# A change to a kernel

A Trainium2 kernel in raw Bass. Each change is traced through the code before it is run; then its result is given, and at the end why.

## The inputs

From the reference program:

~~~python
D_MODEL = 1024
BATCH = 1
SEQ = 512
DEPTH = 2
DEC_BATCH = 8
DEC_SEQ = 16
PAST_LEN = 256
CHUNK = 64
N_HEADS = 8
HEAD_DIM = 64
ATT_W = N_HEADS * HEAD_DIM
IDX_HEADS = 4
IDX_DIM = 64
TOPK_MAX = 256
CONV_W = 512
CONV_K = 3
D_FF = 2816
Q_BLOCK = 64
ROPE_THETA = 10000.0
EPS = 1e-6
NEG = -1e30
IDX_SCALE = (IDX_DIM ** -0.5) * (IDX_HEADS ** -0.5)
IN_SIZES = (ATT_W, ATT_W, ATT_W, IDX_HEADS * IDX_DIM, IDX_DIM, IDX_HEADS, CONV_W, CONV_W, CONV_W, 2 * D_MODEL)
W_IN_COLS = sum(IN_SIZES)
kernel_name = 'dsa_shortconv_macaron_stream_step'
_drawn_inputs = setup_inputs
def setup_inputs(seed: int = 0) -> dict:
    key = jax.random.key(seed)
    ks = jax.random.split(key, 20)
    f = jnp.float32
    def w(k, shape, fan_in):
        return jax.random.normal(k, shape, f) * (fan_in ** -0.5)
    def gain(k, shape):
        return 1.0 + 0.01 * jax.random.normal(k, shape, f)
    return {
        'x_prompt': jax.random.normal(ks[0], (BATCH, SEQ, D_MODEL), f),
        'x_sample': jax.random.normal(ks[1], (DEC_BATCH, DEC_SEQ, D_MODEL), f),
        'cache_k': jax.random.normal(ks[2], (DEPTH, DEC_BATCH, PAST_LEN, N_HEADS, HEAD_DIM), f),
        'cache_v': jax.random.normal(ks[3], (DEPTH, DEC_BATCH, PAST_LEN, N_HEADS, HEAD_DIM), f),
        'cache_kidx': jax.random.normal(ks[4], (DEPTH, DEC_BATCH, PAST_LEN, IDX_DIM), f),
        'state_conv': jax.random.normal(ks[5], (DEPTH, DEC_BATCH, CONV_K - 1, CONV_W), f),
        'ffn1_norm': gain(ks[6], (DEPTH, D_MODEL)),
        'ffn1_up': w(ks[7], (DEPTH, D_MODEL, 2 * D_FF), D_MODEL),
        'ffn1_down': w(ks[8], (DEPTH, D_FF, D_MODEL), D_FF),
        'mix_norm': gain(ks[9], (DEPTH, D_MODEL)),
        'w_in': w(ks[10], (DEPTH, D_MODEL, W_IN_COLS), D_MODEL),
        'conv_w': w(ks[11], (DEPTH, CONV_K, CONV_W), CONV_K),
        'w_branch': w(ks[12], (DEPTH, ATT_W + CONV_W, D_MODEL), ATT_W),
        'w_out': w(ks[13], (DEPTH, D_MODEL, D_MODEL), D_MODEL),
        'ffn2_norm': gain(ks[14], (DEPTH, D_MODEL)),
        'ffn2_up': w(ks[15], (DEPTH, D_MODEL, 2 * D_FF), D_MODEL),
        'ffn2_down': w(ks[16], (DEPTH, D_FF, D_MODEL), D_FF),
        'final_norm': gain(ks[17], (D_MODEL,)),
    }
def setup_inputs(seed=0):
    import zlib
    import numpy as np
    out = dict(_drawn_inputs(seed))
    spreads = {}
    factors = {'ffn1_norm': 4.025,
     'ffn2_norm': 51.784,
     'final_norm': 188.797,
     'mix_norm': 3.648,
     'cache_k': 3.185,
     'cache_v': 4.357}
    for name, (base, spread) in spreads.items():
        noise = np.random.default_rng([zlib.crc32(name.encode()), seed]).standard_normal(out[name].shape)
        drawn = base * np.exp(spread * noise) if base else spread * noise
        out[name] = __import__('jax').numpy.asarray(drawn.astype(out[name].dtype))
    for name, factor in factors.items():
        out[name] = (out[name] * factor).astype(out[name].dtype)
    return out
~~~

## The kernel

This version passes the check below. Parts that the changes do not touch are left out, as marked.

~~~python
from contextlib import ExitStack
import numpy as np
import concourse.bass as bass
from concourse import mybir
D_MODEL, SEQ, DEPTH, STREAMS, NEW, PAST = 1024, 512, 2, 8, 16, 256
HEADS, HD, ATT_W = 8, 64, 512
IDX_HEADS, CONV_W, D_FF = 4, 512, 2816
EPS = 1e-6
TOP_PROMPT = min(256, SEQ // 4)
TOP_STREAM = min(256, (PAST + NEW) // 4)
P = 128
T = SEQ + STREAMS * NEW
KEYS = PAST + NEW
HALF = T // 2
KB = D_MODEL // P
TT = T // P
# ... lines 17 to 39 left out
RESULTS = FFN2_RES + FFN_TILES
# ... lines 41 to 57 left out
ITEM_OF = [i for i, units in enumerate(ITEMS) for _ in units]
PROMPT_BEFORE = [sum(k == "prompt" for k, _, _ in ATT_UNITS[:u]) for u in range(NU)]
# ... lines 60 to 66 stand in the diff
for _i in range(LATE_CONV * KB):
# ... lines 68 to 70 left out
F = mybir.dt.float32
# ... lines 72 to 76 left out
def build(nc, wts, x_in, gains_in, cos_in, sin_in, ident_in, bmask_in, convw_in, state_in,
          kcache_in, vcache_in, kidx_in, y_out, k_out, v_out, ki_out, conv_out):
    ctx = ExitStack()
    with ctx:
# ... lines 81 to 83 left out
        def new(name, shape, dt=F):
            offset = spot[0]
            spot[0] += (int(np.prod(shape[1:])) * (2 if dt == B16 else 4) + 31) // 32 * 32
            assert spot[0] <= nc.sbuf_usable_end, (name, spot[0] - nc.sbuf_usable_end)
            return at(name, shape, dt, offset), offset
        x, _ = new("x", [P, KB, T])
        h_hi, _ = new("h_hi", [P, KB, T], R)
        h_lo, _ = new("h_lo", [P, KB, T], R)
# ... lines 92 to 104 left out
        m_lo, _ = new("m_lo", [P, KB, T], R)
# ... lines 106 to 116 left out
        cos_t, cos_at = new("cos_t", [P, T])
        sin_t, sin_at = new("sin_t", [P, T])
# ... lines 119 to 122 left out
        acc, acc_at = new("acc", [P, T])
# ... lines 124 to 136 left out
        tmp, _ = new("tmp", [P, 3, T])
# ... lines 138 to 161 left out
        s_mask, _ = new("s_mask", [P, KEYS], B16)
        bmask, _ = new("bmask", [P, P], B16)
        ident, _ = new("ident", [P, P])
        ident_b, _ = new("ident_b", [P, P], B16)
        spread, _ = new("spread", [P, 2, HEADS, NEW], B16)
        ones, _ = new("ones", [P, 1])
        gains, _ = new("gains", [P, (3 * DEPTH + 1) * KB])
        gain, _ = new("gain", [P, KB])
        convw, _ = new("convw", [P, CB, 3])
        state, _ = new("state", [P, CB, STREAMS, 2])
# ... lines 172 to 178 stand in the diff
        inv, _ = new("inv", [P, 4])
        zero = total[:, 3:4]
        waited, _ = new("waited", [P, 6])
        warm = waited[:, 4:5]
        lin = [ctx.enter_context(nc.psum_tensor(f"lin{i}", [P, 2, 512], F)) for i in range(2)]
        bank = ctx.enter_context(nc.psum_tensor("bank", [P, 4, 512], F))
        logit_banks = [bank[:, 0, :], bank[:, 1, :]]
        turn_banks = [bank[:, 2, :], lin[1][:, 1, :]]
        value_banks = [lin[1][:, 0, :]] + [bank[:, i, :] for i in range(4)]
        out_banks = [bank[:, 3, :], lin[1][:, 0, :]]
        left = [bank[:, 0, 0:HALF], bank[:, 3, 0:HALF]]
        middle = [bank[:, 1, 0:HALF], lin[0][:, 0, 0:HALF]]
# ... lines 191 to 196 stand in the diff
            def __init__(self, name, per_layer, ahead=0):
                self.sem = ctx.enter_context(nc.semaphore(name))
                self.per_layer, self.ahead = per_layer, ahead
            def count(self, L, k):
                return L * self.per_layer + (k + self.ahead)
# ... lines 202 to 208 left out
        evacuated = Signal("evacuated", RESULTS, 2)
# ... lines 210 to 225 left out
        T_summed = Signal("T_summed", 8)
        T_hi_done = Signal("T_hi_done", 8)
        T_ready = Signal("T_ready", 8)
# ... lines 229 to 235 left out
        h_hi_done = Signal("h_hi_done", 3 * KB, KB)
# ... lines 237 to 243 stand in the diff
        tables_scaled = Signal("tables_scaled", 2)
        r2_done = Signal("r2_done", 1)
# ... lines 246 to 251 stand in the diff
        roped = Signal("roped", 11)
# ... lines 253 to 304 left out
        ones_set = ctx.enter_context(nc.semaphore("ones_set"))
# ... lines 306 to 319 left out
        def _(sp):
# ... lines 321 to 333 left out
            def pair_free(L, q):
                sp.wait_ge(strip_ready["S3"].sem, strip_ready["S3"].count(L, q + 1))
                sp.wait_ge(sums_done["S4"].sem, sums_done["S4"].count(L, q + 1))
# ... lines 337 to 376 left out
        def _(pool):
# ... lines 378 to 416 left out
            def gate_conv(L, ct):
                pool.wait_ge(conv_step.sem, conv_step.count(L, 5 * ct + 5))
                pool.wait_ge(evacuated.sem, evacuated.count(L, CONV_RES + 3 * ct + 3))
                nc.gpsimd.tensor_tensor(tmp[:, 2, :], tmp[:, 0, :], tmp[:, 2, :], ALU.mult).then_inc(conv_gated.sem, 1)
# ... lines 421 to 486 left out
        def _(pe):
# ... lines 488 to 494 left out
            def linear(L, n, m, s, hi, lo, blocks=KB, before_last=None, out=None, after_block=None):
                out = res(s) if out is None else out
                pe.wait_ge(evacuated.sem, evacuated.count(L, m - 1))
# ... lines 498 to 505 left out
            def first_linear(L, n, m, p):
                s = n % 2
# ... lines 508 to 514 stand in the diff
                ins.then_inc(tile_done.sem, 1)
            def value_tile(L, j):
                n = MIX_AT + V_AT + j
                pe.wait_ge(lo_ready.sem, lo_ready.count(L, n + 1))
                for c in range(2):
                    w = [z[:, n % 2, c * ATT_W:(c + 1) * ATT_W] for z in (w_hi, w_lo)]
                    for t in range(TT):
                        tok = [z[:, 2 * j + c, t * P:(t + 1) * P] for z in (h_hi, h_lo)]
                        for i, (a, b) in enumerate(((0, 0), (0, 1), (1, 0))):
                            ins = nc.tensor.matmul(value_banks[t], tok[a], w[b], start=j == c == i == 0,
                                                   stop=2 * j + c == KB - 1 and i == 2)
# ... lines 526 to 540 stand in the diff
                def after_block():
                    if next(blocks) == SPREAD_AFTER:
                        spread_r(L, p)
                linear(L, n, m, n % 2, h_hi, h_lo, out=res(m % 2), after_block=after_block)
            def product(L, q, i, name):
                strip_ = {"M1": "A11", "M2": "A12", "M3": "S4", "M4": "A22", "M5": "S1", "M6": "S2", "M7": "S3"}[name]
# ... lines 547 to 561 left out
            def m1(L, q, i):
                if i >= 2:
                    pe.wait_ge(silu_done.sem, silu_done.count(L, hidden_of(q - 2) + 1))
                product(L, q, i, "M1")
            def m6(L, q, i):
                if i >= 2:
                    pe.wait_ge(c21_out.sem, c21_out.count(L, q - 1))
                product(L, q, i, "M6")
            def m5(L, q, i):
                if i >= 2:
                    pe.wait_ge(c12_out.sem, c12_out.count(L, q - 1))
                product(L, q, i, "M5")
# ... lines 574 to 579 left out
            def m2(L, q, i):
                pe.wait_ge(u1_kept.sem, u1_kept.count(L, q + 1))
                product(L, q, i, "M2")
            def m7(L, q, i):
                pe.wait_ge(u2_kept.sem, u2_kept.count(L, q + 1))
                product(L, q, i, "M7")
# ... lines 586 to 606 stand in the diff
                    m3(L, q + i - 1, i - 1)
                    m2(L, q + i, i)
                    m7(L, q + i, i)
                    m5(L, q + i, i)
# ... lines 611 to 633 left out
            def idx_unit(L, u):
# ... lines 635 to 638 left out
                rows = qi_both[:, h, (t - 1) * P:t * P]
# ... lines 640 to 652 left out
            def logits(L, u):
                kind, a, h = ATT_UNITS[u]
                if kind == "stream":
# ... lines 656 to 660 left out
                    rows = spread[:, a % 2, :, :].rearrange("p h t -> p (h t)")
# ... lines 662 to 667 left out
                else:
# ... lines 669 to 671 left out
                    rows = slice(a * P, (a + 1) * P)
# ... lines 673 to 721 left out
            def turn_rows(L, u):
                b = ATT_UNITS[u][1]
                pe.wait_ge(o_rows_out.sem, o_rows_out.count(L, b + 1))
                nc.tensor.transpose(out_banks[ITEM_OF[u] % 2][:, P:2 * P], o_rows[:, :],
                                    ident[:, :]).then_inc(o_rows_turned.sem, 1)
            pe.wait_ge(ones_set, 1)
            with pe.Fori(0, DEPTH) as L:
# ... lines 729 to 745 left out
                pe.wait_ge(evacuated.sem, evacuated.count(L, m - 1))
                for part_ in range(2):
# ... lines 748 to 752 left out
                        ins = passes(res(m % 2), n % 2, c, h_hi[:, b, :], h_lo[:, b, :], b == 0, b == KB - 1)
# ... lines 754 to 759 stand in the diff
                                              ident[64:64 + IDX_HEADS, 64:64 + IDX_HEADS])
# ... lines 761 to 767 left out
                pe.wait_ge(evacuated.sem, evacuated.count(L, m - 1))
# ... lines 769 to 775 left out
                pe.wait_ge(evacuated.sem, evacuated.count(L, m))
                for step in range(NU + 3):
# ... lines 778 to 781 left out
                    def piece(tile, c):
                        n, m = CONV_AT + EARLY_CONV + tile, CONV_RES + EARLY_CONV + tile
                        if c == 0:
                            pe.wait_ge(evacuated.sem, evacuated.count(L, m))
# ... lines 786 to 798 left out
                with pe.Fori(0, KB // 2) as jj:
                    pe.wait_ge(evacuated.sem, evacuated.count(L, GATE_RES))
                    for j2 in range(2):
                        for s in range(2):
                            if s:
                                pe.wait_ge(o_kept.sem, o_kept.count(L, NI))
                            pe.wait_ge(evacuated.sem, evacuated.count(L, GATE_RES - 1 + 2 * j2 + s + 4 * jj))
# ... lines 806 to 831 left out
        def _(act):
# ... lines 833 to 837 left out
            def norm_block(L, p, j):
                nc.scalar.activation(h_hi[:, j, :], x[:, j, :], ACT.Copy,
                                     scale=gain[:, j:j + 1]).then_inc(h_hi_done.sem, 1)
                if j:
                    act.wait_ge(acc_done.sem, acc_done.count(L, (p - 1) * KB + j))
# ... lines 843 to 849 stand in the diff
                    act.wait_ge(evacuated.sem, evacuated.count(L, m0 + j + 1))
# ... lines 851 to 868 left out
            def silus(L, q, i):
# ... lines 870 to 873 left out
                nc.scalar.activation(tmp[:, 0, HALF:T], tmp[:, 0, HALF:T], ACT.Silu).then_inc(silu_done.sem, 1)
            def keep_g(L, q, slot):
                act.wait_ge(g_made.sem, g_made.count(L, q + 1))
                nc.scalar.activation(g_hi[:, slot, :], tmp[:, 0, :], ACT.Copy).then_inc(g_hi_done.sem, 1)
            def hi_tokens(L, f, k):
                rows, cols = ((0, slice(0, HALF)), (1, slice(0, HALF)), (1, slice(HALF, T)))[k]
                nc.scalar.activation(h_hi[:, 4 * rows:4 * rows + 4, cols], h_scaled[rows][:, :, cols],
                                     ACT.Copy).then_inc(B_hi_done.sem, 1)
            def segment(L, f, g, q, n):
# ... lines 883 to 887 left out
                else:
                    act.wait_ge(sums_done["S1"].sem, sums_done["S1"].count(L, q + 1))
# ... lines 890 to 925 left out
            def ffn(L, f, n0, m0):
                q = f * NP
                for k in range(PLAIN):
# ... lines 929 to 931 left out
                    act.wait_ge(evacuated.sem, evacuated.count(L, m0 + 1 + 2 * k))
                    nc.scalar.activation(tmp[:, 1, :], tmp[:, 0, :], ACT.Silu).then_inc(silu_done.sem, 1)
                    if more:
                        split(L, n0 + 2 * k + 3)
# ... lines 936 to 942 stand in the diff
                n0, m0 = n0 + 2 * PLAIN, m0 + 2 * PLAIN
                for g in range(len(GROUPS)):
# ... lines 945 to 950 left out
                    else:
                        if f == 0:
                            act.wait_ge(strip_ready["S1"].sem, strip_ready["S1"].count(L, NP))
                            act.wait_ge(strip_ready["S4"].sem, strip_ready["S4"].count(L, NP))
                            act.dma_start(cos_t[:, :], cos_in).then_inc(tables_in.sem, 16)
                            act.dma_start(sin_t[:, :], sin_in).then_inc(tables_in.sem, 16)
                        closing(L, n0, m0, (1, 3)[f])
                    n0, m0 = n0 + KB, m0 + KB
            def relu(L, u):
# ... lines 960 to 963 left out
                nc.scalar.activation(prob[:, u % 2, 0:n], bank[:, u % 4, 0:n], ACT.Relu).then_inc(relu_done.sem, 1)
# ... lines 965 to 1046 left out
            with act.Fori(0, DEPTH) as L:
# ... lines 1048 to 1175 left out
                with act.Fori(0, KB // 2) as jj:
                    for j2 in range(2):
                        for s in range(2):
                            split(L, GATE_AT + 3 * j2 + s + 2, jj, 6)
                            act.wait_ge(evacuated.sem, evacuated.count(L, GATE_RES + 1 + 2 * j2 + s + 4 * jj))
                            nc.scalar.activation(tmp[:, s, :], tmp[:, s, :], ACT.Sigmoid).then_inc(gate_done.sem, 1)
                        split(L, GATE_AT + 3 * j2 + 4, jj, 6)
                        act.wait_ge(mixed.sem, mixed.count(L, 3 * j2 + 3 + 6 * jj))
                        nc.scalar.activation(m_hi[:, 2 * jj + j2, :], tmp[:, 2, :], ACT.Copy).then_inc(m_hi_done.sem, 1)
# ... lines 1185 to 1192 left out
        def _(dve):
            def leave(L, n, m, s, out, scaled_by, factor=None):
# ... lines 1195 to 1200 left out
                ins.then_inc(evacuated.sem, 1)
            def arm(norm):
                nc.vector.memset(acc[:, :], 0.0)
                nc.vector.tensor_copy(gain[:, :], gains[:, bass.ds(norm * KB, KB)]).then_inc(armed.sem, 1)
            def norm_block(L, p, j):
                dve.wait_ge(h_hi_done.sem, h_hi_done.count(L, (p - 1) * KB + j + 1))
                nc.vector.scalar_tensor_tensor(out=h_lo[:, j, :], in0=x[:, j, :], scalar=gain[:, j:j + 1],
                                               in1=h_hi[:, j, :].bitcast(F), op0=ALU.mult,
                                               op1=ALU.subtract).then_inc(h_ready.sem, 1)
                dve.wait_ge(sq_done.sem, sq_done.count(L, (p - 1) * KB + j + 1))
# ... lines 1211 to 1238 stand in the diff
                for j in range(KB):
                    dve.wait_ge(tile_done.sem, tile_done.count(L, n0 + j + 1))
                    nc.vector.scalar_tensor_tensor(out=halves(x[:, j, :]), in0=res((m0 + j) % 2), scalar=factor,
                                                   in1=halves(x[:, j, :]), op0=ALU.mult,
                                                   op1=ALU.add).then_inc(evacuated.sem, 1)
                    norm_block(L, p, j)
                reciprocal_root(L, p)
            def add_strips(L, q, i, name):
                raw_ = raw_pair[i % 2]
                if name == "S1":
                    sem, count = pairs_landed(L, q)
                    if q:
                        dve.wait_ge(strip_ready["S1"].sem, strip_ready["S1"].count(L, q))
                    dve.wait_ge(sem, count)
                    out, a, b, op = S1_sum[:, :], raw_[:, 2, :], raw_[:, 3, :], ALU.add
                elif name == "S2":
                    dve.wait_ge(sums_done["S1"].sem, sums_done["S1"].count(L, q + 1))
                    if q >= 2:
                        dve.wait_ge(strip_ready["S4"].sem, strip_ready["S4"].count(L, q if i == 0 else q - 1))
                    out, a, b, op = S2_sum[i % 2][:, :], S1_sum[:, :], raw_[:, 0, :], ALU.subtract
                elif name == "S3":
                    out, a, b, op = raw_[:, 2, :], raw_[:, 0, :], raw_[:, 2, :], ALU.subtract
                else:
                    dve.wait_ge(strip_ready["S2"].sem, strip_ready["S2"].count(L, q + 1))
                    out, a, b, op = S2_sum[i % 2][:, :], raw_[:, 1, :], S2_sum[i % 2][:, :], ALU.subtract
                nc.vector.tensor_tensor(out, a, b, op).then_inc(sums_done[name].sem, 1)
            def lo_strip(L, q, i, name):
                src = {"S1": S1_sum[:, :], "S2": S2_sum[i % 2][:, :], "S4": S2_sum[i % 2][:, :],
                       "S3": raw_pair[i % 2][:, 2, :]}[name]
                dve.wait_ge(strip_hi_done[name].sem, strip_hi_done[name].count(L, q + 1))
                nc.vector.tensor_tensor(strip_lo[name][:, :], src, strip_hi[name][:, :].bitcast(F),
                                        ALU.subtract).then_inc(strip_ready[name].sem, 1)
            def keep_u2(L, q, i):
# ... lines 1272 to 1275 left out
                nc.vector.tensor_tensor(u2[i % 2], middle[i % 2], u1[i % 2], ALU.add).then_inc(u2_kept.sem, 1)
            def keep_u3(L, q, i):
# ... lines 1278 to 1280 left out
                nc.vector.tensor_tensor(u3, middle[i % 2], u1[i % 2], ALU.add).then_inc(u3_kept.sem, 1)
            def c22(L, q, i):
# ... lines 1283 to 1286 left out
                nc.vector.tensor_tensor(tmp[:, 1, HALF:T], right[i % 2], u3, ALU.add).then_inc(c22_out.sem, 1)
            def c21(L, q, i):
                dve.wait_ge(product_done["M4"].sem, product_done["M4"].count(L, q + 1))
                nc.vector.tensor_tensor(tmp[:, 1, 0:HALF], middle[i % 2], u1[i % 2], ALU.add).then_inc(c21_out.sem, 1)
            def c12(L, q, i):
# ... lines 1292 to 1294 left out
                nc.vector.tensor_tensor(tmp[:, 0, HALF:T], right[i % 2], u2[i % 2], ALU.add).then_inc(c12_out.sem, 1)
            def gate(L, q):
                dve.wait_ge(silu_done.sem, silu_done.count(L, hidden_of(q) + 1))
                dve.wait_ge(c21_out.sem, c21_out.count(L, q + 1))
                nc.vector.tensor_tensor(tmp[:, 0, :], tmp[:, 0, :], tmp[:, 1, :], ALU.mult).then_inc(g_made.sem, 1)
            def lo_g(L, q, slot):
                dve.wait_ge(g_hi_done.sem, g_hi_done.count(L, hidden_of(q) + 1))
                nc.vector.tensor_tensor(g_lo[:, slot, :], tmp[:, 0, :], g_hi[:, slot, :].bitcast(F),
                                        ALU.subtract).then_inc(g_ready.sem, 1)
            def lo_tokens(L, f, k):
                rows, cols = ((0, slice(0, HALF)), (1, slice(0, HALF)), (1, slice(HALF, T)))[k]
                dve.wait_ge(B_hi_done.sem, B_hi_done.count(L, 3 * f + k + 1))
                at_ = (slice(None), slice(4 * rows, 4 * rows + 4), cols)
                nc.vector.tensor_tensor(h_lo[at_], h_scaled[rows][:, :, cols], h_hi[at_].bitcast(F),
                                        ALU.subtract).then_inc(B_ready.sem, 1)
# ... lines 1310 to 1326 stand in the diff
                        c22(L, q + i - 1, i - 1)
                        lo_strip(L, q + i, i, "S1")
                    if more:
                        add_strips(L, q + i + 1, i + 1, "S1")
                        add_strips(L, q + i + 1, i + 1, "S2")
                    keep_u2(L, q + i, i)
                    if more:
                        add_strips(L, q + i + 1, i + 1, "S3")
# ... lines 1335 to 1340 stand in the diff
                        c12(L, q + i - 1, i - 1)
                    lo_strip(L, q + i, i, "S4")
# ... lines 1343 to 1345 left out
                    if more:
                        lo_strip(L, q + i + 1, i + 1, "S3")
# ... lines 1348 to 1354 left out
            def scale_tokens(L, f, c):
                nc.vector.scalar_tensor_tensor(out=h_scaled[c // 4][:, c % 4, :], in0=x[:, c, :], scalar=gain[:, c:c + 1],
                                               in1=r[:, :], op0=ALU.mult, op1=ALU.mult).then_inc(h_scaled_done.sem, 1)
# ... lines 1358 to 1376 stand in the diff
            def ffn(L, f, n0, m0):
                done, q = 0, f * NP
                take_r(L, (0, 2)[f])
                dve.wait_ge(r_ready.sem, r_ready.count(L, (0, 2)[f]))
                nc.vector.memset(waited[:, 0:1], 0.0)
                for k in range(PLAIN):
                    hidden = f * FB + k
                    leave(L, n0 + 2 * k, m0, 0, tmp[:, 0, :], r[:, :])
# ... lines 1385 to 1414 stand in the diff
                    q += SEGMENTS[g]
                    if g < len(GROUPS) - 1:
                        for j in range(KB):
                            dve.wait_ge(tile_done.sem, tile_done.count(L, n0 + j + 1))
                            nc.vector.scalar_tensor_tensor(out=halves(x[:, j, :]), in0=res(j % 2), scalar=0.5,
                                                           in1=halves(x[:, j, :]), op0=ALU.mult,
# ... lines 1421 to 1426 stand in the diff
            def scores_of(t):
# ... lines 1428 to 1445 left out
            def find_top(L, k):
# ... lines 1447 to 1450 left out
                nc.vector.memset(waited[:, 0:1], 0.0)
# ... lines 1452 to 1454 left out
            def take_top(L, k):
                dve.wait_ge(top_found.sem, top_found.count(L, k + 1))
                nc.vector.memset(waited[:, 0:1], 0.0)
# ... lines 1458 to 1463 left out
            def masks_from_scores(L):
# ... lines 1465 to 1474 left out
                nc.vector.tensor_scalar(s_mask[:, PAST:KEYS], lowest, -2e38, MASK, ALU.is_gt,
                                        ALU.mult).then_inc(masks_ready.sem, 1)
            def rope_result(L, m, out, turns, factor, between):
                rows = slice(0, 64) if turns == 2 else slice(0, P)
# ... lines 1479 to 1488 left out
                ins.then_inc(evacuated.sem, 1)
                if between:
                    between()
                nc.vector.tensor_tensor(other, other, sin_t[:, :], ALU.mult).then_inc(sin_done.sem, 1)
                dve.wait_ge(sin_done.sem, sin_done.count(L, turns + 1))
                nc.vector.tensor_tensor(out, out, other, ALU.add).then_inc(roped.sem, 1)
            def row_max(L, u):
# ... lines 1496 to 1501 left out
                nc.vector.memset(waited[:, 1 + u % 3:2 + u % 3], 0.0)
# ... lines 1503 to 1505 left out
            def invert(L, u):
# ... lines 1507 to 1511 left out
                nc.vector.reciprocal(inv[:, to:to + 1], total[:, u % 3:u % 3 + 1]).then_inc(inv_done.sem, 1)
# ... lines 1513 to 1548 left out
            def lo_v(L, pair):
                cols = slice(pair * P, (pair + 1) * P)
                dve.wait_ge(v_hi_done.sem, v_hi_done.count(L, pair + 1))
# ... lines 1552 to 1561 stand in the diff
            dve.wait_ge(armed.sem, armed.count(0, 0))
            for j in range(KB):
# ... lines 1564 to 1566 left out
            nc.vector.tensor_copy(ident_b[:, :], ident[:, :]).then_inc(ident_in_place, 1)
            reciprocal_root(0, 0)
            with dve.Fori(0, DEPTH) as L:
# ... lines 1570 to 1577 left out
                def rope_next(out, factor=None, between=None):
                    nonlocal m, turns
                    rope_result(L, m, out, turns, factor, between)
# ... lines 1581 to 1591 stand in the diff
                rope_next(qiT[:, 0, :], between=scale_sin)
                rope_next(qiT[:, 1, :])
                def qi_lo(c):
                    dve.wait_ge(idx_hi.sem, idx_hi.count(L, c + 1))
                    for par in range(2):
                        lane, other = slice(64 * par, 64 * par + 64), slice(64 - 64 * par, 128 - 64 * par)
# ... lines 1598 to 1604 left out
                nc.vector.tensor_tensor(ki_lo[:, :], kiT[:, :], ki_hi[:, :].bitcast(F),
# ... lines 1606 to 1611 stand in the diff
                        in1=r_tok[:, :].unsqueeze(2).to_broadcast([P, TT, IDX_HEADS]),
                        op0=ALU.mult, op1=ALU.mult).then_inc(wi_ready.sem, 1)
# ... lines 1614 to 1626 left out
                nc.vector.tensor_tensor(own, own, bmask[:, :], ALU.add).then_inc(scores_ready.sem, 1)
# ... lines 1628 to 1642 left out
                nc.vector.tensor_tensor(r2[:, :], r[:, :], r[:, :], ALU.mult).then_inc(r2_done.sem, 1)
# ... lines 1644 to 1646 left out
                for t in range(TT):
                    ins = nc.vector.tensor_scalar(v_sb[:, t, :], value_banks[t], r_tok[:, t:t + 1], None, ALU.mult)
                    if t == 0:
                        ins.then_inc(evacuated.sem, 1)
                ins.then_inc(v_scaled.sem, 1)
                m += 1
                def conv_result(n, m, s):
# ... lines 1654 to 1660 left out
                    elif what == 1:
                        dve.wait_ge(tile_done.sem, tile_done.count(L, n + 1))
                        dve.wait_ge(evacuated.sem, evacuated.count(L, m))
                        nc.vector.tensor_tensor(halves(tmp[:, 1, :]), res(s), halves(tmp[:, 0, :]),
                                                ALU.mult).then_inc(evacuated.sem, 1)
                    else:
                        dve.wait_ge(evacuated.sem, evacuated.count(L, m))
# ... lines 1668 to 1713 left out
                with dve.Fori(0, KB // 2) as jj:
                    for j2 in range(2):
# ... lines 1716 to 1719 left out
                        nc.vector.tensor_tensor(halves(tmp[:, 0, :]), bank[:, 0:2, 0:HALF], halves(tmp[:, 0, :]),
                                                ALU.mult).then_inc(mixed.sem, 1)
                        nc.vector.tensor_tensor(halves(tmp[:, 1, :]), bank[:, 2:4, 0:HALF], halves(tmp[:, 1, :]),
                                                ALU.mult).then_inc(mixed.sem, 1)
                        dve.wait_ge(mixed.sem, mixed.count(L, 3 * j2 + 2 + 6 * jj))
                        nc.vector.tensor_tensor(tmp[:, 2, :], tmp[:, 0, :], tmp[:, 1, :], ALU.add).then_inc(mixed.sem, 1)
                        dve.wait_ge(m_hi_done.sem, m_hi_done.count(L, j2 + 1 + 2 * jj))
                        nc.vector.tensor_tensor(m_lo[:, 2 * jj + j2, :], tmp[:, 2, :],
                                                m_hi[:, 2 * jj + j2, :].bitcast(F), ALU.subtract).then_inc(m_ready.sem, 1)
                closing(L, OUT_AT, OUT_RES, 2, 1.0)
# ... lines 1730 to 1737 stand in the diff
    return KEYS if kind == "stream" else (a + 1) * P
def blocks_of(u):
    return (unit_columns(u) + P - 1) // P
def kernel(x_prompt, x_sample, cache_k, cache_v, cache_kidx, state_conv, ffn1_norm, ffn1_up, ffn1_down,
# ... lines 1742 to 1768 left out
    for L in range(DEPTH):
# ... lines 1770 to 1798 left out
    for L in range(DEPTH):
        norms += [a["ffn1_norm"][L], a["mix_norm"][L], a["ffn2_norm"][L]]
    norms.append(a["final_norm"])
    half = HD // 2
# ... lines 1803 to 1847 left out
~~~

## The check

Each version is built for the chip and then run in the instruction-level simulator with its race detector on. The run must end, and the outputs must be finite and agree with the reference within bounds. A version can fail by a data race, a semaphore race, a deadlock, NaN or inf, wrong values, a read of memory that it has not written, or a refusal by the build. The simulator fills memory that was never written with NaN and refuses most reads of bytes that still belong to an earlier tile.

## Change 1, to the kernel above

~~~diff
--- before.py
+++ after.py
@@ -60,7 +60,9 @@
 CONV_AT, CONV_RES = GATE_AT - 3 * CB, GATE_RES - 3 * CB
 assert GATE_AT % 2 == FFN_TILES % 2 == PLAIN * 2 % 2 == TILES % 2 == RESULTS % 2 == MIX_AT % 2 == MIX_RES % 2 == CONV_AT % 2 == CONV_RES % 2 == 0
 EARLY_CONV = 6
-SPREAD_AFTER = 4
+SPREAD_AFTER = 1
+SUM_BEFORE = 6
+PART = T // 4
 BEFORE_V = 5
 LATE_CONV = 3 * CB - EARLY_CONV
 PIECES = [[] for _ in range(NU + 3)]
@@ -172,7 +174,7 @@
         tails, _ = new("tails", [P, CB, 2 + 2 * STREAMS])
         top8, _ = new("top8", [P, 4, 8])
         wi, _ = new("wi", [P, TT, IDX_HEADS])
-        stats, _ = new("stats", [P, 3, TT])
+        pick, _ = new("pick", [P, 1])
         r_tok, _ = new("r_tok", [P, TT])
         neg_max, _ = new("neg_max", [P, 4])
         total, _ = new("total", [P, 4])
@@ -191,6 +193,10 @@
         right = [bank[:, 2, 0:HALF], lin[0][:, 1, 0:HALF]]
         def halves(ap):
             return ap.rearrange("p (a n) -> p a n", a=2)
+        def quarters(ap):
+            return ap.rearrange("p (a n) -> p a n", a=4)
+        mean, root_, step_, root_inv = [tmp[:, 2, i * PART:(i + 1) * PART] for i in range(4)]
+        spread_out = bank[:, 0:4, 0:PART]
         def res(slot):
             return lin[slot][:, :, 0:HALF]
         class Signal:
@@ -237,7 +243,6 @@
         h_ready = Signal("h_ready", 3 * KB, KB)
         sum_done = Signal("sum_done", 3, 1)
         mean_done = Signal("mean_done", 3, 1)
-        diag_done = Signal("diag_done", 3, 1)
         spread_done = Signal("spread_done", 3, 1)
         r_ready = Signal("r_ready", 3, 1)
         tables_in = Signal("tables_in", 32)
@@ -246,6 +251,7 @@
         root_done = Signal("root_done", 3, 1)
         newton = Signal("newton", 15, 5)
         turned_wi = Signal("turned_wi", 1)
+        r_turned = Signal("r_turned", 1)
         wi_ready = Signal("wi_ready", 1)
         swapped = Signal("swapped", 11)
         sin_done = Signal("sin_done", 11)
@@ -508,7 +514,7 @@
                 pe.wait_ge(evacuated.sem, evacuated.count(L, m - 1))
                 pe.wait_ge(lo_ready.sem, lo_ready.count(L, n + 1))
                 for c in range(KB):
-                    if c == KB - 1:
+                    if c == SUM_BEFORE:
                         sum_squares(L, p)
                     pe.wait_ge(h_ready.sem, h_ready.count(L, (p - 1) * KB + c + 1))
                     ins = passes(res(m % 2), s, c, h_hi[:, c, :], h_lo[:, c, :], c == 0, c == KB - 1)
@@ -526,15 +532,16 @@
                 ins.then_inc(tile_done.sem, 1)
             def sum_squares(L, p):
                 pe.wait_ge(acc_done.sem, acc_done.count(L, p * KB))
-                for t in range(TT):
-                    ins = nc.tensor.matmul(bank[:, 2, t:t + 1], acc[:, t * P:(t + 1) * P], ones[:, 0:1],
-                                           start=True, stop=True)
+                for g in range(4):
+                    ins = nc.tensor.matmul(bank[32 * g:32 * g + 32, 2, 0:PART], ones[:, 0:1].to_broadcast([P, 32]),
+                                           acc[:, g * PART:(g + 1) * PART], start=True, stop=True)
                 ins.then_inc(sum_done.sem, 1)
             def spread_r(L, p):
-                pe.wait_ge(diag_done.sem, diag_done.count(L, p))
-                for half in range(2):
-                    ins = nc.tensor.matmul(bank[:, 2 + half, 0:HALF], ones[:, 0:1].to_broadcast([P, P]),
-                                           tmp[:, 2, half * HALF:(half + 1) * HALF], start=True, stop=True)
+                pe.wait_ge(newton.sem, newton.count(L, 5 * p))
+                for g in range(4):
+                    rows = slice(32 * g, 32 * g + 32)
+                    ins = nc.tensor.matmul(bank[:, g, 0:PART], pick[rows, 0:1].to_broadcast([32, P]),
+                                           root_inv[rows, :], start=True, stop=True)
                 ins.then_inc(spread_done.sem, 1)
             def second_linear(L, n, m, p):
                 blocks = iter(range(KB))
@@ -586,21 +593,29 @@
             def segment(L, f, g, q, m):
                 e = SEGMENTS[g] - 1
                 if g == 0:
-                    pe.wait_ge(T_ready.sem, T_ready.count(L, 4 * f + 4))
-                m6(L, q, 0)
-                m5(L, q, 0)
-                if g == 0:
+                    pe.wait_ge(T_ready.sem, T_ready.count(L, 4 * f + 1))
+                    m6(L, q, 0)
+                    pe.wait_ge(T_ready.sem, T_ready.count(L, 4 * f + 2))
+                    m5(L, q, 0)
                     pe.wait_ge(B_ready.sem, B_ready.count(L, 3 * f + 1))
-                m1(L, q, 0)
-                if g == 0:
+                    m1(L, q, 0)
                     pe.wait_ge(B_ready.sem, B_ready.count(L, 3 * f + 2))
-                m2(L, q, 0)
-                m7(L, q, 0)
+                    m2(L, q, 0)
+                    pe.wait_ge(T_ready.sem, T_ready.count(L, 4 * f + 3))
+                    m7(L, q, 0)
+                else:
+                    m6(L, q, 0)
+                    m1(L, q, 0)
+                    m5(L, q, 0)
+                    m2(L, q, 0)
+                    m7(L, q, 0)
                 for i in range(1, e + 1):
                     m1(L, q + i, i)
                     if i == 1:
                         pe.wait_ge(evacuated.sem, evacuated.count(L, m))
                     m6(L, q + i, i)
+                    if g == 0 and i == 1:
+                        pe.wait_ge(T_ready.sem, T_ready.count(L, 4 * f + 4))
                     m4(L, q + i - 1, i - 1)
                     if g == 0 and i == 1:
                         pe.wait_ge(B_ready.sem, B_ready.count(L, 3 * f + 3))
@@ -754,6 +769,10 @@
                     ins.then_inc(tile_done.sem, 1)
                     n += 1
                 m += 1
+                pe.wait_ge(r_ready.sem, r_ready.count(L, 1))
+                for t in range(TT):
+                    nc.tensor.matmul(bank[:, 2, 32 + t:33 + t], r[0:1, t * P:(t + 1) * P], ones[0:1, 0:1],
+                                     start=True, stop=True)
                 for t in range(TT):
                     ins = nc.tensor.transpose(bank[:, 2, IDX_HEADS * t:IDX_HEADS * (t + 1)],
                                               wiT[64:64 + IDX_HEADS, t * P:(t + 1) * P],
@@ -843,7 +862,7 @@
                 nc.scalar.activation(sq[:, :], x[:, j, :], ACT.Square).then_inc(sq_done.sem, 1)
             def root(L, p):
                 act.wait_ge(mean_done.sem, mean_done.count(L, p))
-                nc.scalar.activation(stats[:, 1, :], stats[:, 0, :], ACT.Sqrt).then_inc(root_done.sem, 1)
+                nc.scalar.activation(root_, mean, ACT.Sqrt).then_inc(root_done.sem, 1)
             def closing(L, n0, m0, p):
                 for j in range(KB):
                     split(L, n0 + j + 2)
@@ -936,7 +955,7 @@
                     act.wait_ge(evacuated.sem, evacuated.count(L, m0 + 2 + 2 * k))
                     nc.scalar.activation(g_hi[:, k, :], tmp[:, 2, :], ACT.Copy).then_inc(g_hi_done.sem, 1)
                     if k:
-                        for i, name in enumerate((("T1", "T3"), ("T2", "T4"))[k - 1]):
+                        for i, name in enumerate((("T1", "T2"), ("T3", "T4"))[k - 1]):
                             act.wait_ge(T_summed.sem, T_summed.count(L, 4 * f + 2 * k - 1 + i))
                             nc.scalar.activation(T_hi[name][:, :, :], T_sum[name][:, :, :],
                                                  ACT.Copy).then_inc(T_hi_done.sem, 1)
@@ -1211,28 +1230,22 @@
                 nc.vector.tensor_tensor(acc[:, :], acc[:, :], sq[:, :], ALU.add).then_inc(acc_done.sem, 1)
             def reciprocal_root(L, p):
                 k = 5 * (p - 1)
-                mean, table_root, step = stats[:, 0, :], stats[:, 1, :], stats[:, 2, :]
                 dve.wait_ge(sum_done.sem, sum_done.count(L, p))
-                nc.vector.tensor_scalar(mean, bank[:, 2, 0:TT], 1.0 / D_MODEL, EPS,
+                nc.vector.tensor_scalar(mean, bank[:, 2, 0:PART], 1.0 / D_MODEL, EPS,
                                         ALU.mult, ALU.add).then_inc(mean_done.sem, 1)
                 dve.wait_ge(root_done.sem, root_done.count(L, p))
-                nc.vector.reciprocal(r_tok[:, :], table_root).then_inc(newton.sem, 1)
+                nc.vector.reciprocal(root_inv, root_).then_inc(newton.sem, 1)
                 dve.wait_ge(newton.sem, newton.count(L, k + 1))
-                nc.vector.tensor_tensor(step, r_tok[:, :], r_tok[:, :], ALU.mult).then_inc(newton.sem, 1)
+                nc.vector.tensor_tensor(step_, root_inv, root_inv, ALU.mult).then_inc(newton.sem, 1)
                 dve.wait_ge(newton.sem, newton.count(L, k + 2))
-                nc.vector.tensor_tensor(step, step, mean, ALU.mult).then_inc(newton.sem, 1)
+                nc.vector.tensor_tensor(step_, step_, mean, ALU.mult).then_inc(newton.sem, 1)
                 dve.wait_ge(newton.sem, newton.count(L, k + 3))
-                nc.vector.tensor_scalar(step, step, -0.5, 1.5, ALU.mult, ALU.add).then_inc(newton.sem, 1)
+                nc.vector.tensor_scalar(step_, step_, -0.5, 1.5, ALU.mult, ALU.add).then_inc(newton.sem, 1)
                 dve.wait_ge(newton.sem, newton.count(L, k + 4))
-                nc.vector.tensor_tensor(r_tok[:, :], r_tok[:, :], step, ALU.mult).then_inc(newton.sem, 1)
-                dve.wait_ge(newton.sem, newton.count(L, k + 5))
-                nc.vector.tensor_tensor(tmp[:, 2, :].rearrange("p (t q) -> p t q", t=TT),
-                                        ident[:, :].unsqueeze(1).to_broadcast([P, TT, P]),
-                                        r_tok[:, :].unsqueeze(2).to_broadcast([P, TT, P]),
-                                        ALU.mult).then_inc(diag_done.sem, 1)
+                nc.vector.tensor_tensor(root_inv, root_inv, step_, ALU.mult).then_inc(newton.sem, 1)
             def take_r(L, p):
                 dve.wait_ge(spread_done.sem, spread_done.count(L, p))
-                nc.vector.tensor_copy(halves(r[:, :]), bank[:, 2:4, 0:HALF]).then_inc(r_ready.sem, 1)
+                nc.vector.tensor_copy(quarters(r[:, :]), spread_out).then_inc(r_ready.sem, 1)
             def closing(L, n0, m0, p, factor):
                 arm(3 * L + p)
                 dve.wait_ge(armed.sem, armed.count(L, p))
@@ -1310,17 +1323,17 @@
             def first_strips(L, q):
                 for name in ("S1", "S2", "S3"):
                     add_strips(L, q, 0, name)
+            def early_strips(L, q):
+                lo_strip(L, q, 0, "S2")
+                lo_strip(L, q, 0, "S1")
             def segment(L, f, g, q):
                 e, slot0 = SEGMENTS[g] - 1, GROUPS[g] - SEGMENTS[g]
-                lo_strip(L, q, 0, "S2")
-                add_strips(L, q, 0, "S4")
-                lo_strip(L, q, 0, "S1")
                 if g == 0:
+                    early_strips(L, q)
                     lo_tokens(L, f, 0)
                     lo_tokens(L, f, 1)
+                    lo_sums(L, f, "T3")
                 lo_strip(L, q, 0, "S3")
-                if g == 0:
-                    lo_tokens(L, f, 2)
                 for i in range(e + 1):
                     more = i < e
                     if i:
@@ -1335,6 +1348,11 @@
                         lo_strip(L, q + i + 1, i + 1, "S2")
                     if i:
                         c21(L, q + i - 1, i - 1)
+                    else:
+                        add_strips(L, q, 0, "S4")
+                        if g == 0:
+                            lo_sums(L, f, "T4")
+                            lo_tokens(L, f, 2)
                     if more:
                         add_strips(L, q + i + 1, i + 1, "S4")
                     if i:
@@ -1358,19 +1376,19 @@
             def add_tokens(L, f, name):
                 one, two = h_scaled[0], h_scaled[1]
                 early, late = slice(0, HALF), slice(HALF, T)
-                k = ("T1", "T3", "T2", "T4").index(name)
+                k = ("T1", "T2", "T3", "T4").index(name)
                 if k == 0:
                     dve.wait_ge(h_scaled_done.sem, h_scaled_done.count(L, KB * (f + 1)))
                 if name == "T2":
                     dve.wait_ge(T_summed.sem, T_summed.count(L, 4 * f + 1))
                 if name == "T4":
-                    dve.wait_ge(T_summed.sem, T_summed.count(L, 4 * f + 3))
+                    dve.wait_ge(T_summed.sem, T_summed.count(L, 4 * f + 2))
                 a, b = {"T1": (one[:, :, late], one[:, :, early]), "T3": (two[:, :, late], one[:, :, late]),
                         "T2": (two[:, :, late], T_sum["T1"][:, :, :]),
                         "T4": (two[:, :, early], T_sum["T2"][:, :, :])}[name]
                 nc.vector.tensor_tensor(T_sum[name][:, :, :], a, b, ALU.subtract).then_inc(T_summed.sem, 1)
             def lo_sums(L, f, name):
-                k = ("T1", "T3", "T2", "T4").index(name)
+                k = ("T1", "T2", "T3", "T4").index(name)
                 dve.wait_ge(T_hi_done.sem, T_hi_done.count(L, 4 * f + k + 1))
                 nc.vector.tensor_tensor(T_lo[name][:, :, :], T_sum[name][:, :, :], T_hi[name][:, :, :].bitcast(F),
                                         ALU.subtract).then_inc(T_ready.sem, 1)
@@ -1385,30 +1403,27 @@
                     if k == 0:
                         for c in range(4):
                             scale_tokens(L, f, c)
+                    if k == 1:
+                        add_tokens(L, f, "T1")
+                        add_tokens(L, f, "T2")
                     dve.wait_ge(silu_done.sem, silu_done.count(L, hidden + 1))
                     nc.vector.tensor_tensor(tmp[:, 1, :], tmp[:, 1, :], r[:, :],
                                             ALU.mult).then_inc(silu_scaled.sem, 1)
-                    if k == 1:
-                        add_tokens(L, f, "T2")
-                        add_tokens(L, f, "T4")
                     dve.wait_ge(silu_scaled.sem, silu_scaled.count(L, f * PLAIN + k + 1))
                     leave(L, n0 + 2 * k + 1, m0, 1, tmp[:, 2, :], tmp[:, 1, :])
                     if k == 0:
                         for c in range(4, 8):
                             scale_tokens(L, f, c)
+                    if k == 1:
+                        add_tokens(L, f, "T3")
+                        add_tokens(L, f, "T4")
                     dve.wait_ge(g_hi_done.sem, g_hi_done.count(L, hidden + 1))
                     nc.vector.tensor_tensor(g_lo[:, k, :], tmp[:, 2, :], g_hi[:, k, :].bitcast(F),
                                             ALU.subtract).then_inc(g_ready.sem, 1)
-                    if k == 0:
-                        add_tokens(L, f, "T1")
-                        add_tokens(L, f, "T3")
                     if k == 1:
+                        first_strips(L, q)
+                        lo_sums(L, f, "T2")
                         lo_sums(L, f, "T1")
-                        lo_sums(L, f, "T3")
-                        first_strips(L, q)
-                    if k == 2:
-                        lo_sums(L, f, "T2")
-                        lo_sums(L, f, "T4")
                 n0, m0 = n0 + 2 * PLAIN, m0 + 2 * PLAIN
                 for g in range(len(GROUPS)):
                     segment(L, f, g, q)
@@ -1421,6 +1436,8 @@
                                                            op1=ALU.add).then_inc(evacuated.sem, 1)
                             if j == 5:
                                 first_strips(L, q)
+                            if j == 6:
+                                early_strips(L, q)
                     else:
                         closing(L, n0, m0, (1, 3)[f], 0.5)
                     n0, m0 = n0 + KB, m0 + KB
@@ -1552,10 +1569,13 @@
                 nc.vector.tensor_tensor(v_lo[:, 0:4, cols], v_sb[:, 0:4, cols], v_hi[pair % 2][:, :, :].bitcast(F),
                                         ALU.subtract).then_inc(v_split.sem, 1)
             nc.vector.memset(ones[:, :], 1.0).then_inc(evacuated.sem, 1)
-            nc.vector.memset(zero[:, :], 0.0).then_inc(evacuated.sem, 1)
+            nc.vector.memset(pick[:, :], 0.0).then_inc(evacuated.sem, 1)
+            nc.vector.memset(zero[:, :], 0.0)
             nc.vector.memset(neg_max[:, :], 0.0).then_inc(mixed.sem, 1)
             dve.wait_ge(evacuated.sem, 2)
-            nc.vector.memset(waited[:, 0:1], 0.0).then_inc(ones_set, 1)
+            for g in range(4):
+                ins = nc.vector.memset(pick[32 * g:32 * g + 1, :], 1.0)
+            ins.then_inc(ones_set, 1)
             dve.wait_ge(ones_set, 1)
             dve.wait_ge(gains_landed, 16)
             arm(0)
@@ -1581,11 +1601,11 @@
                     m, turns = m + 1, turns + 1
                 dve.wait_ge(tables_in.sem, tables_in.count(L, 32))
                 dve.wait_ge(spread_done.sem, spread_done.count(L, 1))
-                nc.vector.tensor_tensor(halves(cos_t[:, :]), halves(cos_t[:, :]), bank[:, 2:4, 0:HALF],
+                nc.vector.tensor_tensor(quarters(cos_t[:, :]), quarters(cos_t[:, :]), spread_out,
                                         ALU.mult).then_inc(tables_scaled.sem, 1)
                 dve.wait_ge(tables_scaled.sem, tables_scaled.count(L, 1))
                 def scale_sin():
-                    nc.vector.tensor_tensor(halves(sin_t[:, :]), halves(sin_t[:, :]), bank[:, 2:4, 0:HALF],
+                    nc.vector.tensor_tensor(quarters(sin_t[:, :]), quarters(sin_t[:, :]), spread_out,
                                             ALU.mult).then_inc(tables_scaled.sem, 1)
                     take_r(L, 1)
                     dve.wait_ge(tables_scaled.sem, tables_scaled.count(L, 2))
@@ -1606,6 +1626,8 @@
                                         ALU.subtract).then_inc(idx_split.sem, 1)
                 def take_wi():
                     dve.wait_ge(turned_wi.sem, turned_wi.count(L, 1))
+                    nc.vector.tensor_copy(r_tok[:, :], bank[:, 2, 32:32 + TT]).then_inc(r_turned.sem, 1)
+                    dve.wait_ge(r_turned.sem, r_turned.count(L, 1))
                     nc.vector.scalar_tensor_tensor(
                         out=wi[:, :, :], in0=bank[:, 2, 0:TT * IDX_HEADS].rearrange("p (t h) -> p t h", t=TT),
                         scalar=(64 ** -0.5) * (IDX_HEADS ** -0.5),
@@ -1730,8 +1752,8 @@
                 ffn(L, 1, FFN2_AT, FFN2_RES)
             dve.wait_ge(spread_done.sem, spread_done.count(DEPTH, 0))
             for j in range(KB):
-                nc.vector.scalar_tensor_tensor(out=halves(x[:, j, :]), in0=halves(x[:, j, :]),
-                                               scalar=gain[:, j:j + 1], in1=bank[:, 2:4, 0:HALF],
+                nc.vector.scalar_tensor_tensor(out=quarters(x[:, j, :]), in0=quarters(x[:, j, :]),
+                                               scalar=gain[:, j:j + 1], in1=spread_out,
                                                op0=ALU.mult, op1=ALU.mult).then_inc(y_scaled, 1)
 def unit_columns(u):
     kind, a, _ = ATT_UNITS[u]
~~~

### Trace

1. The hunks in order.
- Constants: `SPREAD_AFTER` 4 to 1, `SUM_BEFORE = 6`, `PART = T // 4` = 160.
- `stats` is replaced by `pick` [128, 1].
- New views: `quarters`; `mean, root_, step_, root_inv` as four 160-column slices of `tmp[:, 2]`; `spread_out = bank[:, 0:4, 0:PART]`.
- `diag_done` is removed and `r_turned` is added.
- `first_linear`: `sum_squares` moves from c = 7 to c = 6.
- `sum_squares`: four matmuls into `bank[32g:32g+32, 2, 0:160]`. `spread_r`: waits on `newton`, four K=32 matmuls into banks 0 to 3.
- PE `segment`: staged `T_ready` waits 4f+1 to 4f+4, and a new m6/m1/m5 order for g > 0.
- PE: five matmuls turn `r[0:1]` into `bank[:, 2, 32:37]`.
- ACT `root`: uses the new views. ACT T copies: order T1, T2, T3, T4.
- DVE `reciprocal_root` and `take_r`: new views, diagonal product removed.
- DVE `segment`: `early_strips`, with `lo_sums` T3/T4, S4 and `lo_tokens` 2 moved.
- `add_tokens` and `lo_sums`: index order, T4's wait.
- DVE `ffn`: T sums all at k == 1, then `lo_sums` T2, T1. `early_strips` at j == 6.
- Setup memsets of `pick` and `zero`.
- Rope tables, `take_wi` and the final scaling read the new places.

2. Are the new matmul operands legal? In `sum_squares` the stationary operand is `ones` broadcast [128, 32], the moving one is [128, 160], and the output starts at partitions 0, 32, 64, 96. The Trainium skill, "TensorE: Matmul & The Clock Gate", requires the tile position to match start partitions at those values. In `spread_r`, `pick[rows]` and `root_inv[rows]` both start at 32g and each row tile writes its own bank g. That meets the warning in the Trainium skill, "PSUM — Partial Sum Buffer", that different row tiles must not share a bank. 160 fp32 columns fit one bank.

3. Is the value of r right? Quadrant g of `bank[:, 2, 0:160]` holds the sums of tokens 160g to 160g+159 on all 32 partitions, so `mean` reads only written bytes. `pick` is 1.0 on partition 32g and 0 elsewhere, so bank g receives `root_inv[32g]` on all partitions. `quarters(r)` maps bank g to tokens 160g onward. The layout agrees.

4. Do the newton counts hold? There are five increments per call, 15 per layer, 5 ahead. `count(L, 5p)` for p = 0, L = 0 is 5, reached by the last product of `reciprocal_root(0, 0)`. For p = 1 it is 10. For L = 1, p = 0 it is 20, after four calls. The wait on the finished `root_inv` is exact.

5. Setup. `ones` and `pick` give `evacuated` its two advance increments, and the wait for 2 orders the zero fill of `pick` before the four 1.0 writes. PE waits on `ones_set`. `zero` loses its own increment and is followed by incrementing DVE memsets; its reader is in lines left out.

6. PLAIN is not printed. ACT indexes a two-entry tuple with `k - 1`, so k reaches at most 2. The old DVE code needs `k == 2` to reach 4 `T_ready` increments per f, matching `Signal("T_ready", 8)`. PLAIN is 3.

7. T sums, f = 0, L = 0. DVE at k = 1 sums T1, T2, T3, T4, bringing `T_summed` to 1, 2, 3, 4. T2 waits for 1 (T1) and T4 waits for 2 (T2), both correct for the new order. ACT at k = 1 waits for 1 and 2 and copies T1, T2, so `T_hi_done` is 1, 2. At k = 2 it waits for 3 and 4 and copies T3, T4, giving 3, 4.

8. Can DVE and ACT block each other? At the end of k = 1 DVE waits in `lo_sums` "T2" for `T_hi_done` 2 and in "T1" for 1. ACT makes those copies at its own k = 1, right after the `g_hi` copy, and needs only sums already issued. T3 and T4 wait for 3 and 4 inside `segment`, after ACT's k = 2. No cycle forms here. `T_ready` rises in the order T2, T1, T3, T4.

9. Does PE's staging match that order? The strip table pairs M6 with S2, M5 with S1, M7 with S3 and M4 with A22. With S1 = A21+A22, S2 = S1−A11, S3 = A11−A21 and T1 = B12−B11, T2 = B22−T1, T3 = B22−B12, this is the Winograd form: S2·T2, S1·T1, S3·T3, A22·T4. The T operand lines of `product` are left out. On that pairing, m6 waits for 1 (T2), m5 for 2 (T1), m7 for 3 (T3) and m4 for 4 (T4), all matching.

10. Does `first_strips` moving before `lo_sums` matter? It already ran at k == 1, and only its position against two independent subtractions changes.

11. S4 at i = 0 is now added after `keep_u2(q, 0)`, which needs products M1 and M6. Could those need S4? m6 uses S2 and m1 uses A11; only m3 uses S4, and it comes at PE's i = 1. `add_strips(q+1, "S2")` now precedes S4(q). For q ≥ 2 it waits for `strip_ready["S4"]` count (q+1)−1 = q, meaning S4 of q−1, which the previous segment finished. It writes slot 1 while S4(q) uses slot 0. `sums_done["S4"]` still rises q then q+1, since the i = 0 call precedes the `more` call. `lo_strip(q, "S4")` follows it.

12. T4 and `B_ready` 3 are produced after `keep_u2(q, 0)` and `lo_strip(q+1, "S2")`. PE waits for them only after m1(q+1) and m6(q+1), which need S2(q+1) and `evacuated` count m, both earlier on DVE. `lo_strip(q+1, "S2")` needs ACT's high copy of S2(q+1), which presumably waits on m6(q); ACT's order in `segment` is left out. For g > 0, `early_strips` at j = 6 waits on ACT's high copies of S2 and S1 for the new q while `evacuated` for j = 6 is already given but j = 7 is not. Whether ACT issues those copies before a wait on j = 7 is in lines left out.

13. The spread now overwrites banks 0 and 1 as well. In the FFN these hold `left[0]` and `middle[0]`. `spread_r` runs in the second linear, after the down tiles and the closing, whose inputs depend on the gate that follows c21 and c12. The next writers of banks 0 to 3 are m6, m5 and m1, behind `T_ready`, which DVE raises after `take_r`. After the rope spread, the new bank-2 matmuls wait for `r_ready` count 1, raised by `take_r` after the cos and sin reads on DVE. The first later writer of banks 0 and 1 (`idx_unit`) has its waits left out.

14. `r_tok` was written by `reciprocal_root` and is now written only in `take_wi`. The five matmuls put token 128t+p at column 32+t. The transposes that follow use columns 0 to 19 and clear only bits, not data. Matmuls complete in program order, so `turned_wi` covers them. `r_turned` orders the copy before the `wi` product. The other printed reader, `r_tok[:, t:t + 1]` for `v_sb`, stands later on DVE than `take_wi`'s definition, and the call site is not printed.

15. `tmp[:, 2]` is now written at `mean`, slightly earlier than the old diagonal write, yet still behind `sum_done`. Ahead of an FFN it is next overwritten by `leave` at k = 0, after `take_r` and so after the spread has read `root_inv`.

16. No printed line gives a fault: counts, pairings and layouts agree. The open risks are, in order, an unseen cycle with ACT's strip order, a race on banks 0 and 1, and a builder refusal of the tiled fp32 matmuls. The riskiest new access is the spread over banks 0 to 3, closed by `pe.wait_ge(newton.sem, newton.count(L, 5 * p))` before it and the `T_ready` and `r_ready` waits after it. The version is expected to pass.

Verdict before the run: it passes the check (chance of passing: 60 in 100).

### Result

The version failed with a data race.

~~~text
PsumBankConflict: PSUM bank conflict (core 0): PE WRITE(bank) and the earlier PE WRITE(bank) both use PSUM bank 6, partitions 0-31, and nothing orders them: the earlier instruction is PE instruction #3153 and engine PE is only synchronized with PE instructions through #3100. PSUM collision: two Tensor Engine matmuls from different row tiles (stationary operands at SBUF partitions 0 and 64, tiling mode 32x128) write the same PSUM bank quadrant (partitions 0-127 and 0-127) without ordering. The PE array runs different row tiles of one tiling mode concurrently; on trn2 this is NRT error 1004 (PSUM_COLLISION) at 4 or more fp32 columns per matmul and silently wrong sums at 1-2 columns.
Prior Instruction I-6014 :  PE Matmult out=[dt.float32@bank_set+1060:[[2048, 128], [1, 1]]] in=[dt.float32@ones_140_set:[[1, 1], [1, 1]], dt.float32@r_85_set+512:[[640, 1], [1, 128]]] start_tensor_calc=True stop_tensor_calc=True tile_size=(32, 128) tile_position=(0, 0) 
Current Instruction I-6015 :  PE Matmult out=[dt.float32@bank_set+1024:[[2048, 128], [1, 4]]] in=[dt.float32@ident_137_set+8256:[[128, 4], [1, 4]], dt.float32@wiT_92_set+40960:[[640, 4], [1, 128]]] start_tensor_calc=True stop_tensor_calc=True is_transpose=True tile_size=(32, 128) tile_position=(64, 0) 
~~~

## Trying a fix

The message names two PE writes to PSUM bank 6, that is `bank[:, 2, :]`. The earlier one, I-6014, is the fifth new matmul: output offset 1060 = 2*512 + 36, column 32 + t with t = 4, with stationary `r[0:1, ...]` at row tile (0, 0). The current one, I-6015, is the first transpose: offset 1024, with stationary `wiT[64:64 + IDX_HEADS, ...]` at (64, 0). Both use tile size (32, 128), and only queue order separates them. The change's five-matmul loop set this off; step 14 trusted program order. A repair must use one row tile or add a completion wait. `take_r` fills `r` alike on all partitions and `ones` is 1.0 everywhere, so partition 64 supplies the same product without a semaphore. The printed `spread_r` gives each row tile its own bank.

~~~diff
--- before.py
+++ after.py
@@ -772,5 +772,5 @@
                 pe.wait_ge(r_ready.sem, r_ready.count(L, 1))
                 for t in range(TT):
-                    nc.tensor.matmul(bank[:, 2, 32 + t:33 + t], r[0:1, t * P:(t + 1) * P], ones[0:1, 0:1],
+                    nc.tensor.matmul(bank[:, 2, 32 + t:33 + t], r[64:65, t * P:(t + 1) * P], ones[64:65, 0:1],
                                      start=True, stop=True)
                 for t in range(TT):
~~~

All ten writes to bank 2 now run in row tile (64, 0), where queue order is enough. Values, columns and semaphore counts stay as they were, and the `r_ready` wait already covers partition 64 of `r`. No space is added. The remaining risk is a second fault further on, not reached before: the later users of banks 0 and 1, or the early reader of `r_tok`. A pass is more likely than not. Chance of passing: 74 in 100.

The patched version passed the check.

The run confirms that one row tile for both loops removes the conflict; the patched version was not run on a chip. It cures the fault and adds no wait. It gives up only a possible overlap of the two loops in the array and no part of the change. "A repair must use one row tile or add a completion wait" is too narrow: separate banks would also do. No printed line shows another place to mend.

## Why change 1 failed

The rule that decides is in the Trainium skill, "PSUM — Partial Sum Buffer": different row tiles of one tiling mode may not write one bank × quadrant together, and software must order them. Disjoint columns do not help. Before the change, no row-0 matmul into that bank was printed directly before the transposes, which share one row tile among themselves.

Where the two tiles overlap on a chip, the skill page reports error 1004 or silently wrong sums (this version was not run on a chip).

The trace in hindsight. Step 14 stopped short at "Matmuls complete in program order, so `turned_wi` covers them." The sentence is true, but it settles the reader's wait only. It does not keep the two writers apart, since an in-order start and end still allows different row tiles to overlap.

Step 2 stated the deciding rule, "different row tiles must not share a bank", and applied it only to `spread_r`. The five new matmuls never got that check, although the code showed `r[0:1, ...]` beside `wiT[64:64 + IDX_HEADS, ...]`, both writing `bank[:, 2]` with no wait between them.

Step 16's "No printed line gives a fault" is therefore false, and it was wrong to call the spread over banks 0 to 3 the riskiest new access. Of the risks that it listed, the strip order of ACT, the use of banks 0 and 1 and the tiled matmuls of `sum_squares` and `spread_r` stand unchanged in the patched version and did not fail the check there. The counts in steps 4, 6 and 7 recount correctly.

To carry over. When a small-K matmul or transpose is added beside another TensorE instruction that writes the same PSUM bank × quadrant, compare the row tiles of their SBUF operands. Writes from different row tiles of one tiling mode must go to different bank × quadrants or have a completion wait or an explicit drain between them, even when their columns are disjoint; for this hazard, writes from the same row tile need none of these.
